# Tail of the FFN-down stage: second-half sum of squares, RMS factor, residual add and output stores

A Trainium2 kernel in raw Bass, reviewed for correctness before it was run.

## The reference

~~~python
import jax, jax.numpy as jnp
from jax import lax
import numpy as np
D_MODEL = 2048
BATCH = 1
SEQ = 512
DEPTH = 1
GRID_W = 64
CTX_LEN = 256
D_MIX = D_MODEL
D_FOURIER = D_MIX // 2
N_FOURIER_GROUPS = 4
FOURIER_GROUP = D_FOURIER // N_FOURIER_GROUPS
D_LRU = D_MIX - D_FOURIER
N_LRU_HEADS = 8
LRU_HEAD = D_LRU // N_LRU_HEADS
LRU_CONV = 4
LRU_C = 8.0
D_FF = 5632
FFN_CONV = 3
N_MOD = 6
EPS = 1e-6
POS_BASE = 10000.0
kernel_name = "hybrid_fourier_rglru_dit_block"
def rms_norm(x, g):
    xf = x.astype(jnp.float32)
    y = xf * lax.rsqrt(jnp.mean(xf * xf, axis=-1, keepdims=True) + EPS)
    return (y * g.astype(jnp.float32)).astype(x.dtype)
def depthwise_conv(x, w, b, left):
    k_w = w.shape[0]
    n = x.shape[1]
    xp = jnp.pad(x, ((0, 0), (left, k_w - 1 - left), (0, 0)))
    y = b
    for k in range(k_w):
        y = y + xp[:, k:k + n] * w[k]
    return y
def grid_pos_embed(n_tokens, dtype):
    rows = n_tokens // GRID_W
    row = jnp.repeat(jnp.arange(rows, dtype=jnp.float32), GRID_W)
    col = jnp.tile(jnp.arange(GRID_W, dtype=jnp.float32), rows)
    quarter = D_MODEL // 4
    freqs = POS_BASE ** (-jnp.arange(quarter, dtype=jnp.float32) / quarter)
    def enc(p):
        ang = p[:, None] * freqs[None, :]
        return jnp.concatenate([jnp.sin(ang), jnp.cos(ang)], axis=-1)
    return jnp.concatenate([enc(row), enc(col)], axis=-1).astype(dtype)
def modulation(cond, w_ada, b_ada):
    m = jax.nn.silu(cond) @ w_ada + b_ada
    return [t[:, None, :] for t in jnp.split(m, N_MOD, axis=-1)]
def modulate(h, shift, scale):
    return h * (1 + scale) + shift
def mixer_inputs(h, w_in, conv_w, conv_b):
    proj = h @ w_in
    u_f, u_x, u_g = jnp.split(proj, [D_FOURIER, D_FOURIER + D_LRU], axis=-1)
    x_c = depthwise_conv(u_x, conv_w, conv_b, LRU_CONV // 2)
    return u_f, x_c, u_g
def lru_coeffs(x_c, w_a, b_a, w_x, b_x, lam):
    bsz, n, _ = x_c.shape
    xh = x_c.reshape(bsz, n, N_LRU_HEADS, LRU_HEAD)
    r = jax.nn.sigmoid((jnp.einsum('blhi,hij->blhj', xh, w_a).reshape(bsz, n, D_LRU) + b_a).astype(jnp.float32))
    i = jax.nn.sigmoid((jnp.einsum('blhi,hij->blhj', xh, w_x).reshape(bsz, n, D_LRU) + b_x).astype(jnp.float32))
    log_a = LRU_C * r * jax.nn.log_sigmoid(lam.astype(jnp.float32))
    a = jnp.exp(log_a)
    inp = jnp.sqrt(-jnp.expm1(2.0 * log_a)) * i * x_c.astype(jnp.float32)
    return a, inp
def linear_scan(a, b, h0, reverse):
    if h0 is not None:
        if reverse:
            b = b.at[:, -1].add(a[:, -1] * h0)
        else:
            b = b.at[:, 0].add(a[:, 0] * h0)
    def combine(e1, e2):
        a1, b1 = e1
        a2, b2 = e2
        return a1 * a2, a2 * b1 + b2
    _, h = lax.associative_scan(combine, (a, b), reverse=reverse, axis=1)
    return h
def bi_rglru(x_c, w_a, b_a, w_x, b_x, lam, h0_fwd, h0_bwd):
    a_f, i_f = lru_coeffs(x_c, w_a[0], b_a[0], w_x[0], b_x[0], lam[0])
    h_f = linear_scan(a_f, i_f, h0_fwd, reverse=False)
    a_b, i_b = lru_coeffs(x_c, w_a[1], b_a[1], w_x[1], b_x[1], lam[1])
    h_b = linear_scan(a_b, i_b, h0_bwd, reverse=True)
    return h_f, h_b
def fourier_mix(u_f, w_f, b_f):
    bsz, n, _ = u_f.shape
    ug = u_f.reshape(bsz, n, N_FOURIER_GROUPS, FOURIER_GROUP).astype(jnp.float32)
    f = jnp.fft.fft2(ug, axes=(1, 3), norm="ortho").real.astype(u_f.dtype)
    y = jnp.einsum('blgc,gcd->blgd', f, w_f).reshape(bsz, n, D_FOURIER)
    return y + b_f
def mixer_output(u_f, h_f, h_b, u_g, w_f, b_f, w_out):
    y_fourier = fourier_mix(u_f, w_f, b_f)
    y_lru = (h_f + h_b).astype(u_g.dtype) * jax.nn.gelu(u_g, approximate=True)
    return jnp.concatenate([y_fourier, y_lru], axis=-1) @ w_out
def conv_ffn(h, w_up, conv_w, conv_b, w_down):
    up = depthwise_conv(h @ w_up, conv_w, conv_b, FFN_CONV // 2)
    g, v = jnp.split(up, 2, axis=-1)
    return (jax.nn.gelu(g, approximate=True) * v) @ w_down
def setup_inputs(seed: int = 0) -> dict:
    key = jax.random.key(seed)
    ks = jax.random.split(key, 32)
    f32 = jnp.float32
    nrm = lambda k, shape, s: jax.random.normal(k, shape, f32) * s
    u = jax.random.uniform(ks[16], (DEPTH, 2, D_LRU), f32, 0.9, 0.999)
    a_base = u ** (1.0 / LRU_C)
    lam = jnp.log(a_base) - jnp.log1p(-a_base)
    return {
        "x": nrm(ks[0], (BATCH, SEQ, D_MODEL), 1.0),
        "c": nrm(ks[1], (BATCH, D_MODEL), 1.0),
        "ctx": nrm(ks[2], (BATCH, CTX_LEN, D_MODEL), 1.0),
        "c_ctx": nrm(ks[3], (D_MODEL,), 1.0),
        "w_ada": nrm(ks[4], (DEPTH, D_MODEL, N_MOD * D_MODEL), 0.5 * D_MODEL ** -0.5),
        "b_ada": nrm(ks[5], (DEPTH, N_MOD * D_MODEL), 0.01),
        "g_mix_pre": 1.0 + nrm(ks[6], (DEPTH, D_MODEL), 0.02),
        "g_mix_post": 1.0 + nrm(ks[7], (DEPTH, D_MODEL), 0.02),
        "g_ffn_pre": 1.0 + nrm(ks[8], (DEPTH, D_MODEL), 0.02),
        "g_ffn_post": 1.0 + nrm(ks[9], (DEPTH, D_MODEL), 0.02),
        "w_in": nrm(ks[10], (DEPTH, D_MODEL, D_FOURIER + 2 * D_LRU), D_MODEL ** -0.5),
        "conv_lru_w": nrm(ks[11], (DEPTH, LRU_CONV, D_LRU), LRU_CONV ** -0.5),
        "conv_lru_b": nrm(ks[12], (DEPTH, D_LRU), 0.01),
        "w_rec_gate": nrm(ks[13], (DEPTH, 2, N_LRU_HEADS, LRU_HEAD, LRU_HEAD), LRU_HEAD ** -0.5),
        "b_rec_gate": nrm(ks[14], (DEPTH, 2, D_LRU), 0.01),
        "w_in_gate": nrm(ks[15], (DEPTH, 2, N_LRU_HEADS, LRU_HEAD, LRU_HEAD), LRU_HEAD ** -0.5),
        "b_in_gate": nrm(ks[17], (DEPTH, 2, D_LRU), 0.01),
        "lru_lambda": lam,
        "w_fourier": nrm(ks[18], (DEPTH, N_FOURIER_GROUPS, FOURIER_GROUP, FOURIER_GROUP), FOURIER_GROUP ** -0.5),
        "b_fourier": nrm(ks[19], (DEPTH, D_FOURIER), 0.01),
        "w_out": nrm(ks[20], (DEPTH, D_MIX, D_MODEL), D_MIX ** -0.5),
        "w_up": nrm(ks[21], (DEPTH, D_MODEL, 2 * D_FF), D_MODEL ** -0.5),
        "conv_ffn_w": nrm(ks[22], (DEPTH, FFN_CONV, 2 * D_FF), FFN_CONV ** -0.5),
        "conv_ffn_b": nrm(ks[23], (DEPTH, 2 * D_FF), 0.01),
        "w_down": nrm(ks[24], (DEPTH, D_FF, D_MODEL), D_FF ** -0.5),
    }
def reference(x, c, ctx, c_ctx, w_ada, b_ada, g_mix_pre, g_mix_post, g_ffn_pre, g_ffn_post,
              w_in, conv_lru_w, conv_lru_b, w_rec_gate, b_rec_gate, w_in_gate, b_in_gate,
              lru_lambda, w_fourier, b_fourier, w_out, w_up, conv_ffn_w, conv_ffn_b, w_down):
    n_lat = x.shape[1]
    x = x + grid_pos_embed(n_lat, x.dtype)[None]
    for l in range(DEPTH):
        last = l == DEPTH - 1
        sh1, sc1, gt1, sh2, sc2, gt2 = modulation(c, w_ada[l], b_ada[l])
        csh1, csc1, cgt1, csh2, csc2, cgt2 = modulation(c_ctx[None], w_ada[l], b_ada[l])
        lru_p = (w_rec_gate[l], b_rec_gate[l], w_in_gate[l], b_in_gate[l], lru_lambda[l])
        hc = modulate(rms_norm(ctx, g_mix_pre[l]), csh1, csc1)
        uf_c, xc_c, ug_c = mixer_inputs(hc, w_in[l], conv_lru_w[l], conv_lru_b[l])
        hf_c, hb_c = bi_rglru(xc_c, *lru_p, None, None)
        hx = modulate(rms_norm(x, g_mix_pre[l]), sh1, sc1)
        uf_x, xc_x, ug_x = mixer_inputs(hx, w_in[l], conv_lru_w[l], conv_lru_b[l])
        hf_x, hb_x = bi_rglru(xc_x, *lru_p, hf_c[:, -1], hb_c[:, 0])
        y_x = mixer_output(uf_x, hf_x, hb_x, ug_x, w_fourier[l], b_fourier[l], w_out[l])
        x = x + gt1 * rms_norm(y_x, g_mix_post[l])
        hx2 = modulate(rms_norm(x, g_ffn_pre[l]), sh2, sc2)
        x = x + gt2 * rms_norm(conv_ffn(hx2, w_up[l], conv_ffn_w[l], conv_ffn_b[l], w_down[l]), g_ffn_post[l])
        if not last:
            y_c = mixer_output(uf_c, hf_c, hb_c, ug_c, w_fourier[l], b_fourier[l], w_out[l])
            ctx = ctx + cgt1 * rms_norm(y_c, g_mix_post[l])
            hc2 = modulate(rms_norm(ctx, g_ffn_pre[l]), csh2, csc2)
            ctx = ctx + cgt2 * rms_norm(conv_ffn(hc2, w_up[l], conv_ffn_w[l], conv_ffn_b[l], w_down[l]), g_ffn_post[l])
    return x
_drawn_inputs = setup_inputs
def setup_inputs(seed=0):
    import zlib
    import numpy as np
    out = dict(_drawn_inputs(seed))
    spreads = {}
    factors = {'ctx': 5.817,
     'b_ada': 4.136,
     'g_mix_pre': 7.998,
     'g_mix_post': 8.0,
     'g_ffn_pre': 24.392,
     'g_ffn_post': 31.977,
     'conv_lru_b': 8.0,
     'b_rec_gate': 64.0,
     'b_in_gate': 64.0,
     'b_fourier': 64.0,
     'conv_ffn_b': 49.079}
    for name, (base, spread) in spreads.items():
        noise = np.random.default_rng([zlib.crc32(name.encode()), seed]).standard_normal(out[name].shape)
        drawn = base * np.exp(spread * noise) if base else spread * noise
        out[name] = __import__('jax').numpy.asarray(drawn.astype(out[name].dtype))
    for name, factor in factors.items():
        out[name] = (out[name] * factor).astype(out[name].dtype)
    return out
~~~

## The kernel before

This version passed the check below.

Parts that the change does not touch are left out, as marked.

~~~python
from contextlib import ExitStack
import numpy as np
import concourse.bass as bass
from concourse import mybir
F32 = mybir.dt.float32
F32R = mybir.dt.float32r
ALU = mybir.AluOpType
ACT = mybir.ActivationFunctionType
ds = bass.ds
P = 128
D = 2048
KT = D // P
L = 512
C = 256
GRID = 64
HEADS = 8
GROUPS = 4
GW = 256
FT = 5632 // P
CH = 4
NCH = FT // CH
UNIT = 8 * P
NFREQ = L // 2 + 2
EPS = 1e-6
RING = 5
SLOT0 = 8
UX, UG = {0: (0, 7), 1: (0, 7)}, {0: (0, 7), 1: (0, 7)}
# ... lines 28 to 30 left out
UF = [SLOT0 + 4 * 6 + 2 * n for n in range(2 * GROUPS)]
OUT_H = {}
# ... lines 33 to 36 left out
FIRST = 3
UP, DOWN = {}, {}
# ... lines 39 to 51 left out
UNITS = _n + KT // 2
KEPT = 4
H = L // 2
R0 = UP[1, 0]
WSUM = {}
for _c in range(1, NCH):
    for _p in range(CH):
        WSUM[UP[_c, _p] + 1], WSUM[UP[_c, _p] + 2] = 0, 1
NSUM = 3 * 2 * P
SLOT, BEFORE, TURN = [], [], []
for _n in range(UNITS):
    SLOT.append(_n % RING if _n < R0 else (R0 + 1 + (_n - R0) % 4) % RING)
    BEFORE.append(_n - (RING if _n < R0 else 4))
    TURN.append(SLOT.count(SLOT[-1]))
SUMS0 = R0 % RING
LAST = [(_m, 0, L) for _m in range(4)] + [(_m, 0, H) for _m in range(4, KT)] + [(_m, H, L) for _m in range(4, KT)]
SPLIT = KT
DOWN_TILE = {DOWN[_c] + _u: KT * _c + 2 * _u + 2 for _c in range(NCH) for _u in range(KT // 2)}
COUNT = {}
for _n in range(UNITS):
    COUNT[_n] = _n + 1 - sum(_d <= _n for _d in DOWN_TILE)
AFTER_OUT = {0: (), 1: (), 2: (OUT_H[4][1],), 3: OUT_H[5]}
for _m in range(4, KT):
    AFTER_OUT[_m] = (OUT_H[_m][0] + 4, OUT_H[_m][0] + 5)
AFTER_OUT[KT - 2] = (FFN0, FFN0 + 1)
AFTER_OUT[KT - 1] = (FFN0 + 2,)
NADA = 8
A0UNITS = KT // 2
A0SLOTS = 12
ASLOTS = 3
ACOL = 1024
COLS = (0, 1, 2, 4, 3, 6, 7)
STRIPS = 5
EARLY = 8
STRIPS_AT = {OUT_H[4][1]: (0, 1)}
for _i in range(2, EARLY):
    STRIPS_AT[OUT_H[_i + 5][0]] = (_i,)
FFN_ADA = 5
ADA_RING = []
# ... lines 91 to 96 left out
CROSS_AT = ((), (), (), (), (0, 1), (2, 3), (4, 5), (6, 7), (8,), (9,), (10,), (11,), (12,), (13,), (14,), ())
ADA_SLOT = (4, 4, 4, 4, 0, 4, 4, 4)
ADA_FREE = (0, 1, 2, 0, 3, 5, 6)
SUM_AFTER = {7: 2, 11: 3}
TAKE_AT = {8: 2, 12: 3}
ADA_OUT = (0, 0, 1, 2, 3, 3, 3, 4, 4, 4, 4, 3, 3, 3, 2, 0)
ADA_LOAD = (44, 47, 54, 62, 70)
ADA_CHUNKS = range(8)
FFN_SUM = {4: 5, 8: 6}
PAR = {}
NPAR = 0
# ... lines 108 to 112 left out
LATE = {}
NCONV = NLATE = 0
for _name, _n in (("ffn_conv_w", 3 * 2 * FT), ("ffn_conv_b", 2 * FT), ("row_pos", 8 * (L // GRID)), ("col_pos", 8 * GRID)):
    LATE[_name] = (NLATE, _n)
    NLATE += _n
    if _name == "ffn_conv_b":
        NCONV = NLATE
NPOS = NLATE - NCONV
class Chain:
    def __init__(self, eng, sem):
        self.eng, self.sem, self.k = eng, sem, 0
    def step(self, ins):
        ins.then_inc(self.sem, 1)
        self.k += 1
    def wait(self):
        self.eng.wait_ge(self.sem, self.k)
def build(nc, x1_d, x_t, ctx_t, par_d, late_d, stream, ada0, adabg, gates_d, tabs_d, wf_d, out_t):
    ctx = ExitStack()
    with ctx:
        def sem(name):
            return ctx.enter_context(nc.semaphore(name))
        def sbuf(stack, name, shape, dt=F32, side=None):
            return stack.enter_context(nc.sbuf_tensor(name, shape, dt, side=side))
# ... lines 136 to 151 left out
        w_hi = sbuf(ctx, "w_hi", [P, RING, UNIT], F32R)
        def pcol(name, a=0, n=None):
            at, width = PAR[name]
            return par[:, ds(at + a, width if n is None else n)]
        def lcol(t, name, a=0, n=None, first=0):
            at, width = LATE[name]
            return t[:, ds(at + a - first, width if n is None else n)]
        def tile(t, k, a=0, b=L):
            return t[:, ds(k * L + a, b - a)]
        ones, ident, pick, quarters = pcol("ones"), pcol("ident"), pcol("pick"), pcol("quarters")
# ... lines 162 to 219 left out
            sq1 = sbuf(s, "sq1", [P, 2, L])
            ss1 = sbuf(s, "ss1", [P, L])
            ss_z = sbuf(s, "ss_z", [P, L])
            ss_xz = sbuf(s, "ss_xz", [P, L])
            prod = sbuf(s, "prod", [P, L])
            ada_acc1 = sbuf(s, "ada_acc1", [P, ACOL])
        mixer.close()
        with ExitStack() as s:
            sbuf(s, "late_kept", [P, NCONV])
            sums1_hi = sbuf(s, "sums1_hi", [P, NSUM], F32R)
            cg = sbuf(s, "cg", [P, 2, L])
            cv = sbuf(s, "cv", [P, L])
            act_hi = sbuf(s, "act_hi", [P, CH, L], F32R)
            act_lo = sbuf(s, "act_lo", [P, CH, L], F32R)
        ss2 = up_sum[:, 0:L]
        fin.close()
        def raw_unit(n):
            if n < UNITS - KEPT:
                return w_raw[:, SLOT[n], :]
            i = n - UNITS + KEPT
            return x0[:, 2 * i:2 * i + 2, :].rearrange("p k l -> p (k l)")
        def hi_unit(n):
            if n < UNITS - KEPT:
                return w_hi[:, SLOT[n], :]
            i = n - UNITS + KEPT
            return h_hi[:, 2 * i:2 * i + 2, :].rearrange("p k l -> p (k l)")
        def lo_unit(n):
            if n < UNITS - KEPT:
                return w_lo[:, SLOT[n], :]
            i = n - UNITS + KEPT
            return h_lo[:, 2 * i:2 * i + 2, :].rearrange("p k l -> p (k l)")
        def sums_of(n):
            if WSUM[n]:
                return sums1_raw[:, :], sums1_hi[:, :], sums1_lo[:, :]
            return w_raw[:, SUMS0, 0:NSUM], w_hi[:, SUMS0, 0:NSUM], w_lo[:, SUMS0, 0:NSUM]
        def x1_back(k):
            return (late_raw if k < KT // 2 else x0)[:, KT // 2 + k % 8, :]
        def first_of_two(x):
            return x.rearrange("p (q two) l -> p q two l", two=2)[:, :, 0, H:L]
        def ada_raw(s):
            return ada_raw0[:, :] if s == 0 else ada_raw12[:, s - 1, :]
        def sq_home(k):
            if k % 6 < 2:
                return sq0[:, k % 6, :]
            home = ada_raw0 if k % 6 < 4 else ada_acc0
            return home[:, ds(k % 2 * L, L)]
        def csq_home(k):
            return csq0[:, k % 4, :] if k % 4 < 2 else sq0[:, 1, ds(k % 2 * C, C)]
        def strip_raw(i):
            if i < EARLY:
                return acc[:, ds((12 + 2 * (i % 2)) * L, 2 * L)]
            first = KT // 2 + 2 * ((i - EARLY) % 4)
            half_of = x0 if i < EARLY + 4 else late_raw
# ... lines 273 to 275 left out
        bank = [ctx.enter_context(nc.psum_tensor(f"bank{i}", [P, 512], F32)) for i in range(8)]
# ... lines 277 to 308 left out
        gelu_done, gates_read, exp_done, gap_done, root_done, scan_done, head_done = (
            sem(n) for n in ("gelu_done", "gates_read", "exp_done", "gap_done", "root_done", "scan_done", "head_done"))
        chan_in, tok_in, wf_in = sem("chan_in"), sem("tok_in"), sem("wf_in")
        chan_hi_done, chan_lo_done, tok_hi_done, tok_lo_done, wf_hi_done, wf_lo_done = (
            sem(n) for n in ("chan_hi_done", "chan_lo_done", "tok_hi_done", "tok_lo_done", "wf_hi_done", "wf_lo_done"))
        uf_copied, eo_done, eo_rounded, eo_split = (sem(n) for n in ("uf_copied", "eo_done", "eo_rounded", "eo_split"))
        m_done, m_rounded, m_split = sem("m_done"), sem("m_rounded"), sem("m_split")
        nyq_done, nyq_read = sem("nyq_done"), sem("nyq_read")
        p_done, p_rounded, p_split = sem("p_done"), sem("p_rounded"), sem("p_split")
        yf_done, yf_read = sem("yf_done"), sem("yf_read")
        yc_rounded, yc_ready, y_copied = sem("yc_rounded"), sem("yc_ready"), sem("y_copied")
        h2_pre, h2_rounded, h2_ready = (sem(n) for n in ("h2_pre", "h2_rounded", "h2_ready"))
        seed_g, seed_v, conv_g, conv_v = sem("seed_g"), sem("seed_v"), sem("conv_g"), sem("conv_v")
        ffn_gelu, ffn_prod, ffn_round, ffn_split = (sem(n) for n in ("ffn_gelu", "ffn_prod", "ffn_round", "ffn_split"))
        tail_scaled, out_pool = sem("tail_scaled"), sem("out_pool")
        down_added, out_ready, stored = sem("down_added"), sem("out_ready"), sem("stored")
        def raw_sem(n):
            return (raw_in[SLOT[n]], 16 * TURN[n]) if n < UNITS - KEPT else (kept_in[n - UNITS + KEPT], 16)
        def used(n):
            if n in DOWN_TILE:
                return down_done, DOWN_TILE[n]
            return unit_used, COUNT[n]
        def positions(x, tables, k, n):
            first = NCONV if tables is pos0 else 0
            piece = x[:, k:k + n, :].rearrange("p k (r c) -> p k r c", c=GRID)
            if k < KT // 2:
                rows = L // GRID
                pos = lcol(tables, "row_pos", rows * k, rows * n, first).rearrange("p (k r o) -> p k r o", k=n, o=1)
            else:
                pos = lcol(tables, "col_pos", GRID * (k - KT // 2), GRID * n, first).rearrange("p (k o c) -> p k o c", k=n, o=1)
            return piece, piece, pos.broadcast_to([P, n, L // GRID, GRID])
# ... lines 340 to 342 left out
        UG_BANK = [1, 6, 1, 1, 1, 1, 1, 1]
        UF_BANK = [0, 1, 3, 2, 4, 0, 1, 3]
        M_BANK, P_BANK, Y_BANK = (6, 7), (5, 2), ((5, 2), (6, 7))
        OUT_BANK = (0, 1, 3, 4)
# ... lines 347 to 349 left out
        def _(sp):
            def load_unit(n):
                if n >= UNITS - KEPT:
                    sp.wait_ge(*used(DOWN[NCH - 1] - 1))
                elif BEFORE[n] >= 0:
                    sp.wait_ge(*used(BEFORE[n]))
                sp.dma_start(raw_unit(n), stream[n]).then_inc(raw_sem(n)[0], 16)
            def load_a0(u):
                if u >= A0SLOTS:
                    sp.wait_ge(a0_used, u - A0SLOTS + 1)
                sp.dma_start(ada0_raw[:, u % A0SLOTS, :], ada0[u]).then_inc(a0_in[u % A0SLOTS], 16)
            sp.dma_start(x0[:, 0:4, :], x_t[:, 0:4, :]).then_inc(x_in[0], 16)
            sp.dma_start(pos0[:, :], late_d[:, NCONV:NLATE]).then_inc(pos_in, 16)
            sp.dma_start(par[:, :], par_d).then_inc(par_in, 16)
            for i in range(1, 4):
                sp.dma_start(x0[:, 4 * i:4 * i + 4, :], x_t[:, 4 * i:4 * i + 4, :]).then_inc(x_in[i], 16)
            for i in range(2):
                sp.dma_start(c0[:, 8 * i:8 * i + 8, :], ctx_t[:, 8 * i:8 * i + 8, :]).then_inc(c_in[i], 16)
            for u in range(NADA * A0UNITS):
                load_a0(u)
# ... lines 370 to 373 left out
            for h in range(HEADS):
                if h > 0:
                    sp.wait_ge(gates_done, 2 * h)
                sp.dma_start(g_raw[:, :], gates_d[h]).then_inc(gate_in, 16)
                for n in range(SLOT0 + 4 * h + 4, SLOT0 + 4 * h + 8):
                    load_unit(n)
            def load_strip(i):
                if i > 1:
                    sp.wait_ge(strip_used, i - 1)
                sp.dma_start(strip_raw(i), adabg[STRIPS * KT + i]).then_inc(strip_in[i % 2], 16)
            def load_late_strips():
                sp.wait_ge(*used(OUT_H[KT - 1][1]))
                for i, half_of in enumerate((x0, late_raw)):
                    at = STRIPS * KT + EARLY + 4 * i
                    sp.dma_start(half_of[:, KT // 2:KT, :].rearrange("p (i k) l -> p i (k l)", k=2),
                                 adabg[at:at + 4].rearrange("i p c -> p i c")).then_inc(strip_late[i], 16)
            for n in range(SLOT0 + 4 * HEADS + 4, UNITS):
                load_unit(n)
                if n in STRIPS_AT:
                    if n == OUT_H[4][1]:
                        sp.wait_ge(yc_ready, KT)
                    for i in STRIPS_AT[n]:
                        load_strip(i)
                if n == FFN0 + 3:
                    load_late_strips()
                if n - FFN0 in (6, 8, 9, 11):
                    i = (6, 8, 9, 11).index(n - FFN0)
                    sp.wait_ge(h2_pre, 4 * i + 4)
                    sp.dma_start(x1_d[:, 4 * i:4 * i + 4, :], x1[:, 4 * i:4 * i + 4, :]).then_inc(x1_kept, 16)
            sp.wait_ge(x1_kept, 16 * 4)
            for i, half_of in enumerate((late_raw, x0)):
                sp.dma_start(half_of[:, KT // 2:KT, :], x1_d[:, 8 * i:8 * i + 8, :]).then_inc(x1_in_again, 16)
            for i in range(2 * KT):
                k, at = i % KT, i // KT * H
                if i < KT:
                    sp.wait_ge(out_pool, i + 1)
                else:
                    sp.wait_ge(out_ready, i - KT + 1)
                sp.dma_start(out_t[:, k, at:at + H], x1_back(k)[:, at:at + H]).then_inc(stored, 16)
            sp.wait_ge(stored, 16 * 2 * KT)
        @block.gpsimd
        def _(pool):
            def load_ada(first, stop):
                for q in range(first, stop):
                    slot, _, before = ADA_RING[q]
                    if before >= 0:
                        pool.wait_ge(ada_eaten, before + 1)
                    if q == FFN_ADA * KT:
                        pool.wait_ge(ada_eaten, q)
                    pool.dma_start(ada_raw(slot), adabg[COLS[q // KT] * KT + q % KT]).then_inc(ada_in[slot], 16)
            def load_wf(g):
                pool.wait_ge(m_done, g)
                pool.dma_start(wf_raw[:, :, :], wf_d[g]).then_inc(wf_in, 16)
            pool.wait_ge(turned, NADA)
            pool.wait_ge(mod_made, NADA)
# ... lines 429 to 448 left out
            load_ada(ADA_LOAD[4], len(COLS) * KT)
            pool.wait_ge(x1_in_again, 32)
            for k in range(KT):
                pool.wait_ge(tail_scaled, k + 1)
                x = x1_back(k)[:, 0:H]
                nc.gpsimd.tensor_tensor(x, x, tile(acc, k, 0, H), ALU.add).then_inc(out_pool, 1)
        @block.scalar
        def _(act):
            chain = Chain(act, act_chain)
            a = nc.scalar
            def hi(*units):
                for n in units:
                    act.wait_ge(*raw_sem(n))
                    if n in WSUM:
                        act.wait_ge(blocks_summed, sum(u <= n for u in WSUM))
                        a.activation(hi_unit(n), raw_unit(n), ACT.Copy)
                        raw, high, _ = sums_of(n)
                        a.activation(high, raw, ACT.Copy).then_inc(hi_done, 1)
                    else:
                        a.activation(hi_unit(n), raw_unit(n), ACT.Copy).then_inc(hi_done, 1)
            def square(dst, src, n, fewer=0):
                if n > 1:
                    act.wait_ge(sq_added, n - 1 + fewer)
                a.activation(dst, src, ACT.Square).then_inc(sq_done, 1)
            def std(b, rms):
                a.activation(rms, b[:, 0:rms.shape[-1]], ACT.Sqrt, bias=eps[:, :], scale=1.0 / D).then_inc(std_done, 1)
            act.wait_ge(par_in, 16)
            a.activation(csil[:, :], pcol("cond"), ACT.Sigmoid).then_inc(csig_done, 1)
            chain.step(a.activation(decay[:, 0, :], pcol("lam"), ACT.Abs))
            chain.wait()
            a.activation(decay[:, 1, :], decay[:, 0, :], ACT.Exp, scale=-1.0).then_inc(exp_lam, 1)
            act.wait_ge(csil_done, 2)
            a.activation(tot[:, 20:24], pcol("ones", 0, 4), ACT.Sqrt)
            for k in range(KT):
                act.wait_ge(x_posed, k // 4 + 1)
                if k >= 12:
                    act.wait_ge(sq_added, 8 + 2 * ((k - 12) // 2))
                elif k >= 6:
                    act.wait_ge(sq_added, k - 5)
                a.activation(sq_home(k), x0[:, k, :], ACT.Square).then_inc(sq_done, 1)
            def square_c(k):
                if k % 8 == 0:
# ... lines 491 to 493 left out
                elif k > 1:
                    act.wait_ge(sq_added, KT - 2)
                a.activation(csq_home(k), c0[:, k, :], ACT.Square).then_inc(csq_done, 1)
            for k in range(3):
                square_c(k)
            act.wait_ge(sq_added, KT)
            std(bank[0], ss_x[:, :])
            a.activation(sq0[:, 0, :], bank[0][:, :], ACT.Copy).then_inc(x_total, 1)
            for k in range(3, KT):
                square_c(k)
            act.wait_ge(csq_added, KT)
            std(bank[1], ss_c[:, :])
            def copy_rows(c):
                act.wait_ge(a0_used, A0UNITS * (c + 1))
                if c > 0:
                    act.wait_ge(turned, c)
                a.activation(ada_rows[:, :], bank[5][:, 0:2 * P], ACT.Copy).then_inc(rows_copied, 1)
            def round_h(c):
                for k in range(2 * c, 2 * c + 2):
                    act.wait_ge(h_pre, 2 * k + 1)
                    a.activation(h_hi[:, k, :], x0[:, k, :], ACT.Identity, bias=mod_x[:, k:k + 1]).then_inc(h_rounded, 1)
                    act.wait_ge(h_pre, 2 * k + 2)
                    a.activation(hc_hi[:, k, :], c0[:, k, :], ACT.Identity, bias=mod_c[:, k:k + 1]).then_inc(h_rounded, 1)
# ... lines 517 to 678 left out
            def out_tile(m):
                act.wait_ge(*used(OUT_H[m][1]))
                b = bank[OUT_BANK[m % 4]]
                if m == KT - 1:
                    a.activation(tile(acc, m), b[:, :], ACT.Copy).then_inc(y_copied, 1)
                square(sq1[:, 0, :], b[:, :], KT + 2 * m)
                if m > 0:
                    act.wait_ge(sq_added, KT + 2 * m)
                a.activation(sq1[:, 1, :], b[:, :], ACT.Square, scale=gain_y[:, m:m + 1]).then_inc(sq_done, 1)
                if m < KT - 1:
                    a.activation(tile(acc, m), b[:, :], ACT.Copy).then_inc(y_copied, 1)
            act.wait_ge(yc_ready, KT)
            act.wait_ge(z_scale, 1)
# ... lines 692 to 694 left out
            act.wait_ge(sums_y, 1)
            a.activation(tot[:, 4:8], bank[7][:, 0:4], ACT.Sqrt, bias=eps[:, :], scale=1.0 / D).then_inc(std_done, 1)
            act.wait_ge(x1_total, 1)
            a.activation(tot[:, 12:16], tot[:, 8:12], ACT.Sqrt, bias=eps[:, :], scale=1.0 / D).then_inc(std_done, 1)
            act.wait_ge(late_in, 16)
            for k in range(KT):
                shift = mod_x[:, 3 * KT + k:3 * KT + k + 1]
                act.wait_ge(h2_pre, k + 1)
                a.activation(h_hi[:, k, :], tile(acc, k), ACT.Identity, bias=shift).then_inc(h2_rounded, 1)
                hi(*AFTER_H2.get(k, ()))
                if k == 3:
                    act.wait_ge(strip_used, KT)
                    a.activation(ada_acc1[:, 0:2 * P], bank[2][:, 0:2 * P], ACT.Copy).then_inc(strip_copied, 1)
            def seed(src, dst, at, done):
                a.activation(dst, src, ACT.Identity, bias=lcol(late_par, "ffn_conv_b", at, 1),
                             scale=lcol(late_par, "ffn_conv_w", at * 3 + 1, 1)).then_inc(done, 1)
            def round_act(q):
                a.activation(act_hi[:, q, :], cg[:, q % 2, :], ACT.Copy).then_inc(ffn_round, 1)
            for q in range(4):
                act.wait_ge(t_made, q + 1)
                a.activation(t_hi[:, q, :], t_raw[:, q, :], ACT.Copy).then_inc(t_rounded, 1)
            def round_of(n):
                act.wait_ge(ffn_prod, n + 1)
# ... lines 718 to 736 left out
            def gelu_of(n):
                act.wait_ge(conv_g, n + 1)
                a.activation(cg[:, n % 2, :], cg[:, n % 2, :], ACT.Gelu_apprx_tanh).then_inc(ffn_gelu, 1)
            for n in range(FIRST):
                u = FFN0 + 3 * FIRST + n
# ... lines 742 to 750 left out
            a.activation(first_of_two(h_hi[:, KT // 2:KT, :]), first_of_two(acc[:, KT // 2 * L:KT * L].rearrange("p (k l) -> p k l", l=L)),
                         ACT.Copy).then_inc(t_rounded, 1)
            hi(R0 + 1, R0 + 2)
            seeds_of(CH - 1)
            gelu_of(CH - 1)
            def copy_first(n):
                act.wait_ge(*used(UP[n // CH, n % CH] + 2))
                act.wait_ge(conv_v, n)
                a.activation(up_sum[:, 0:H], bank[UP_BANK(n)[2]][:, 0:H], ACT.Copy).then_inc(first_copied, 1)
            for c in range(1, NCH):
                for p in range(CH):
                    n, u = c * CH + p, UP[c, p]
                    if p != 1 and n > CH:
                        seeds_of(n - 1)
                        gelu_of(n - 1)
                    hi(u + 3)
                    round_of(n - 1)
                    hi(u + 4, u + 5)
                    copy_first(n)
                    hi(u + 6)
                    if p == 0:
                        seeds_of(n)
                        d = DOWN[c - 1]
                        hi(d + 3)
                        gelu_of(n)
                        hi(*range(d + 4, d + 11))
            def tail_root(half):
                act.wait_ge(totals, half + 1)
                a.activation(tot[:, 2 * half:2 * half + 2], bank[4 + half][:, 0:2], ACT.Sqrt, bias=eps[:, :], scale=1.0 / D).then_inc(std_done, 1)
            c = NCH - 1
            seeds_of(FT - 1)
            hi(DOWN[c] + 3)
            gelu_of(FT - 1)
            act.wait_ge(ffn_prod, FT)
            round_act(CH - 1)
            act.wait_ge(ffn_split, FT)
            hi(*range(DOWN[c] + 4, UNITS))
            for i, (m, a0, a1) in enumerate(LAST):
                act.wait_ge(down_added, c * KT + i + 1)
                square(cg[:, i % 2, 0:a1 - a0], tile(acc, m, a0, a1), i + 3 * KT, -2)
                if i == SPLIT + 1:
                    tail_root(0)
            tail_root(1)
        @block.tensor
        def _(pe):
            t = nc.tensor
            def three(out, w, w_l, v, v_l, start, stop):
                t.matmul(out, w, v, start=start, stop=False)
                t.matmul(out, w, v_l, start=False, stop=False)
                return t.matmul(out, w_l, v, start=False, stop=stop)
            def block_of(n, j):
                return hi_unit(n)[:, P * j:P * j + P], lo_unit(n)[:, P * j:P * j + P]
            pe.wait_ge(csil_done, 2)
            for k in range(6):
                pe.wait_ge(sq_done, k + 1)
                t.matmul(bank[0][:, :], ones, sq_home(k), start=k == 0, stop=False).then_inc(sq_added, 1)
            for i in range(5):
                pe.wait_ge(sq_paired, i + 1)
                t.matmul(bank[0][:, :], ones, sq_home(7 + 2 * i), start=False, stop=i == 4).then_inc(sq_added, 2)
            def ada_unit(u):
                i, slot = u % A0UNITS, u % A0SLOTS
# ... lines 812 to 826 left out
            def add_c(k):
                pe.wait_ge(csq_done, k + 1)
                t.matmul(bank[1][:, 0:C], ones, csq_home(k), start=k == 0, stop=k == KT - 1).then_inc(csq_added, 1)
            for k in range(8):
                add_c(k)
# ... lines 832 to 840 left out
            for u in range(2, A0UNITS):
                ada_unit(u)
            pe.wait_ge(std_done, 2)
            pe.wait_ge(x_kept, 1)
            def gates_of_two(k):
# ... lines 846 to 881 left out
            inputs_of_two(KT - 1)
            def half(out, n, which):
                pe.wait_ge(lo_done, n + 1)
                for j in range(8):
# ... lines 886 to 1120 left out
            for kg in range(1, 4):
                for pair in range(FIRST):
                    first_pairs(kg, (pair,))
            def four_tiles(n, kg, b, first, last):
                pe.wait_ge(lo_done, n + 1)
                for j in range(4):
# ... lines 1127 to 1158 left out
            def up_pair(c, p):
# ... lines 1160 to 1163 left out
                elif p == 1:
                    pe.wait_ge(down_added, (c - 1) * KT + KT - 2)
                else:
                    pe.wait_ge(sum_v, n - 1 - CH)
                four_tiles(u, 0, b, 0, KT // 2 - 1)
                if p == 1:
                    pe.wait_ge(down_added, c * KT)
                for w in range(2):
                    seven_products(u + 1 + w, w, b)
                four_tiles(u + 3, 1, b, 0, KT // 2 - 1)
            def down(c):
# ... lines 1175 to 1177 left out
                for m in range(KT):
# ... lines 1179 to 1181 left out
                    if m >= 4:
                        pe.wait_ge(down_added, c * KT + m - 3)
                    if m == 3 and c in FFN_SUM:
                        pe.wait_ge(ada_read, FFN_SUM[c] + 1)
# ... lines 1186 to 1189 left out
            for i, kg in enumerate((2, 3, 0, 1)):
                four_tiles(UP[0, 3] + i, kg, UP_BANK(3), KT // 2, KT // 2 - 1)
            for c in range(1, NCH):
                for p in range(CH):
                    up_pair(c, p)
                    if p == 0:
                        down(c - 1)
            c = NCH - 1
            def last_down(i, ks):
                m, a0, a1 = LAST[i]
                for k in ks:
                    mm = three(bank[m % 4][:, 0:a1 - a0], *block_of(DOWN[c] + m // 2, CH * (m % 2) + k), act_hi[:, k, a0:a1],
                               act_lo[:, k, a0:a1], k == 0, k == CH - 1)
                if k == CH - 1:
                    mm.then_inc(down_done, 1)
            def tail_totals(half):
                pe.wait_ge(sq_added, 3 * KT - 2 + (len(LAST) if half else SPLIT))
                for j in range(2):
                    at = half * H + P * j
                    mm = t.matmul(bank[4 + half][:, j:j + 1], ss2[:, at:at + P], ones[:, 0:1], start=True, stop=True)
                mm.then_inc(totals, 1)
            def tail_spread(half):
                pe.wait_ge(diag_made, 3 + half)
                t.matmul(bank[6 + half][:, 0:H], ones, cv[:, half * H:half * H + H], start=True, stop=True).then_inc(spread, 1)
            pe.wait_ge(ffn_split, FT - 1)
            pe.wait_ge(sum_v, FT - 1 - CH)
            for i in range(4):
                pe.wait_ge(lo_done, DOWN[c] + i // 2 + 1)
                last_down(i, range(CH - 1))
            pe.wait_ge(ffn_split, FT)
            for i in range(4):
                last_down(i, (CH - 1,))
            for i in range(4, len(LAST)):
                if i < KT:
                    pe.wait_ge(lo_done, DOWN[c] + i // 2 + 1)
                pe.wait_ge(down_added, c * KT + i - 3)
                last_down(i, range(CH))
                if i == SPLIT + 1:
                    tail_totals(0)
                if i == SPLIT + 4:
                    tail_spread(0)
            tail_totals(1)
            tail_spread(1)
        @block.vector
        def _(dve):
            chain = Chain(dve, dve_chain)
            v = nc.vector
            def lo(*units):
                for n in units:
                    dve.wait_ge(hi_done, n + 1)
                    if n in WSUM:
                        v.tensor_tensor(lo_unit(n), raw_unit(n), hi_unit(n).bitcast(F32), ALU.subtract)
                        raw, high, low = sums_of(n)
                        v.tensor_tensor(low, raw, high.bitcast(F32), ALU.subtract).then_inc(lo_done, 1)
                    else:
                        v.tensor_tensor(lo_unit(n), raw_unit(n), hi_unit(n).bitcast(F32), ALU.subtract).then_inc(lo_done, 1)
            def add_square(ss, sq, n, first=False, fewer=0):
                dve.wait_ge(sq_done, n + 1)
                if first:
                    v.tensor_copy(ss, sq).then_inc(sq_added, 1)
                else:
                    dve.wait_ge(sq_added, n + fewer)
                    v.tensor_tensor(ss, ss, sq, ALU.add).then_inc(sq_added, 1)
            def inverse_rms(n, rms):
                dve.wait_ge(std_done, n + 1)
                v.reciprocal(rms, rms).then_inc(rms_done, 1)
                dve.wait_ge(rms_done, n + 1)
            eaten = 0
            def eat_ada(blocks):
                nonlocal eaten
                for _i in range(blocks):
# ... lines 1261 to 1265 left out
                    if k == 0:
                        if ADA_FREE[n]:
                            dve.wait_ge(ada_summed, ADA_FREE[n])
                        v.tensor_scalar(dst, ada_raw(s), scale, None, ALU.mult).then_inc(ada_eaten, 1)
                    else:
                        dve.wait_ge(ada_eaten, q)
                        v.scalar_tensor_tensor(dst, ada_raw(s), scale, dst, ALU.mult, ALU.add).then_inc(ada_eaten, 1)
                    eaten += 1
            def take_ada(n, b, col=0):
# ... lines 1275 to 1283 left out
            for k in range(0, KT, 4):
                dve.wait_ge(x_in[k // 4], 16)
                v.tensor_tensor(*positions(x0, pos0, k, 4), ALU.add).then_inc(x_posed, 1)
            for k in range(7, KT, 2):
                dve.wait_ge(sq_done, k + 1)
                v.tensor_tensor(sq_home(k), sq_home(k), sq_home(k - 1), ALU.add).then_inc(sq_paired, 1)
            inverse_rms(0, ss_x[:, :])
            dve.wait_ge(totals0, 1)
            v.tensor_copy(tot[:, 0:4], bank[3][:, 0:4]).then_inc(x_kept, 1)
            lo(0)
            inverse_rms(1, ss_c[:, :])
# ... lines 1295 to 1710 left out
            def pair_sums(n):
                alone_g, alone_v = (bank[i] for i in UP_BANK(n)[:2])
                dve.wait_ge(*used(UP[n // CH, n % CH] + 3))
                chain.wait()
                v.tensor_tensor(up_sum[:, 0:L], up_sum[:, 0:L], alone_g[:, :], ALU.add).then_inc(sum_g, 1)
                v.tensor_tensor(up_sum[:, L:2 * L], up_sum[:, L:2 * L], alone_v[:, :], ALU.add).then_inc(sum_v, 1)
            def add_down(c, m):
                dve.wait_ge(down_done, c * KT + m + 1)
                if c == 0:
                    v.tensor_copy(tile(acc, m), bank[4 + m % 4][:, :]).then_inc(down_added, 1)
                else:
                    v.tensor_tensor(tile(acc, m), tile(acc, m), bank[4 + m % 4][:, :], ALU.add).then_inc(down_added, 1)
            for n in range(FIRST):
                u = FFN0 + 3 * FIRST + n
# ... lines 1725 to 1778 left out
                        lo(d + 9)
            assert eaten == len(COLS) * KT
            chain.step(v.tensor_tensor(gain_d, mod_x[:, 5 * KT:6 * KT], pcol("g_ffn_post"), ALU.mult))
            c = NCH - 1
            pair_sums(FT - 1)
            convolve_pair(FT - 1)
            lo(DOWN[c] + 3)
            multiply(FT - 1)
            split_act(FT - 1, CH - 1)
            def add_last(i):
                m, a0, a1 = LAST[i]
                dve.wait_ge(down_done, c * KT + i + 1)
                v.tensor_tensor(tile(acc, m, a0, a1), tile(acc, m, a0, a1), bank[m % 4][:, 0:a1 - a0], ALU.add).then_inc(down_added, 1)
            def last_square(i):
                _, a0, a1 = LAST[i]
                add_square(ss2[:, a0:a1], cg[:, i % 2, 0:a1 - a0], i + 3 * KT, first=(i == 0), fewer=-2)
            def tail_factor(half):
                rms = tot[:, 2 * half:2 * half + 2]
                inverse_rms(4 + half, rms)
                for j in range(2):
                    at = half * H + P * j
                    ins = v.tensor_scalar(cv[:, at:at + P], ident, tot[:, 2 * half + j:2 * half + j + 1], None, ALU.mult)
                ins.then_inc(diag_made, 1)
            def scale(half, ks):
                at = half * H
                dve.wait_ge(spread, 3 + half)
                for k in ks:
                    piece = tile(acc, k, at, at + H)
                    v.scalar_tensor_tensor(piece, piece, gain_d[:, k:k + 1], bank[6 + half][:, 0:H], ALU.mult, ALU.mult).then_inc(tail_scaled, 1)
            for i in range(len(LAST)):
                add_last(i)
                if i > 0:
                    last_square(i - 1)
                if i < KEPT:
                    lo(DOWN[c] + 4 + i)
                if i == SPLIT + 2:
                    tail_factor(0)
                    chain.wait()
                if i > SPLIT + 4:
                    j = 2 * (i - SPLIT - 5)
                    scale(0, (j, j + 1))
            last_square(len(LAST) - 1)
            scale(0, (14,))
            tail_factor(1)
            scale(0, (15,))
            dve.wait_ge(x1_in_again, 32)
            for k in range(KT):
                scale(1, (k,))
                dve.wait_ge(tail_scaled, KT + k + 1)
                x = x1_back(k)[:, H:L]
                v.tensor_tensor(x, x, tile(acc, k, H, L), ALU.add).then_inc(out_ready, 1)
def dft_tables():
    j, c = np.arange(GW)[:, None], np.arange(GW)[None, :]
    turn = 2 * np.pi * ((j * c) % GW) / GW
    scale = 1 / np.sqrt(L * GW)
    n, k = np.arange(L // 2)[:, None], np.arange(NFREQ)[None, :]
    turn_tok = 2 * np.pi * ((n * k) % L) / L
    sines = np.sin(turn_tok)
    sines[(2 * n * k) % L == 0] = 0.0
    out = np.zeros((4, P, 2 * NFREQ), np.float32)
    for t, table in enumerate((np.cos(turn) * scale, np.sin(turn) * scale, np.cos(turn_tok), sines)):
        width = 2 * table.shape[1]
# ... lines 1841 to 1854 left out
def kernel(**inputs):
# ... lines 1856 to 1922 left out
    args = [nc.dram_tensor(n, val.shape, F32, kind="ExternalInput").ap() for n, val in arrays.items()]
    out = nc.dram_tensor("out_t", (P, KT, L), F32, kind="ExternalOutput").ap()
    kept = nc.dram_tensor("x1_kept_d", (P, KT, L), F32, kind="Internal").ap()
# ... lines 1926 to 1930 left out
~~~

## The change

The change shortens the end of the kernel, where the second half of the tokens is normalised, scaled, added to the kept residual and stored. Squares of the second half are collected in pairs of tiles. The tensor engine finishes their sum with a `ones` matmul that leaves the total on every partition, so no diagonal and spread step is needed there. For twelve of the sixteen tiles the residual add moves to PSUM: identity matmuls put down x1 early, then add the scaled result, and the scalar engine copies two tiles at a time back for one store. The vector engine keeps the last four tiles.

~~~diff
--- before.py
+++ after.py
@@ -65,8 +65,10 @@
     TURN.append(SLOT.count(SLOT[-1]))
 SUMS0 = R0 % RING
 LAST = [(_m, 0, L) for _m in range(4)] + [(_m, 0, H) for _m in range(4, KT)] + [(_m, H, L) for _m in range(4, KT)]
 SPLIT = KT
+SUM_BANK = (4, 0, 1, 2, 3, 6)
+BY_PE = 2 * len(SUM_BANK)
 DOWN_TILE = {DOWN[_c] + _u: KT * _c + 2 * _u + 2 for _c in range(NCH) for _u in range(KT // 2)}
 COUNT = {}
 for _n in range(UNITS):
     COUNT[_n] = _n + 1 - sum(_d <= _n for _d in DOWN_TILE)
@@ -231,8 +233,9 @@
             cv = sbuf(s, "cv", [P, L])
             act_hi = sbuf(s, "act_hi", [P, CH, L], F32R)
             act_lo = sbuf(s, "act_lo", [P, CH, L], F32R)
         ss2 = up_sum[:, 0:L]
+        ss_last = up_sum[:, L:2 * L]
         fin.close()
         def raw_unit(n):
             if n < UNITS - KEPT:
                 return w_raw[:, SLOT[n], :]
@@ -253,8 +256,16 @@
                 return sums1_raw[:, :], sums1_hi[:, :], sums1_lo[:, :]
             return w_raw[:, SUMS0, 0:NSUM], w_hi[:, SUMS0, 0:NSUM], w_lo[:, SUMS0, 0:NSUM]
         def x1_back(k):
             return (late_raw if k < KT // 2 else x0)[:, KT // 2 + k % 8, :]
+        def x1_two(k):
+            at = KT // 2 + k % 8
+            return (late_raw if k < KT // 2 else x0)[:, at:at + 2, H:L]
+        def last_square_home(i):
+            _, a0, a1 = LAST[i]
+            if i < SPLIT:
+                return cg[:, i % 2, 0:a1 - a0]
+            return cg[:, (i - SPLIT) // 2 % 2, ds(i % 2 * H, H)]
         def first_of_two(x):
             return x.rearrange("p (q two) l -> p q two l", two=2)[:, :, 0, H:L]
         def ada_raw(s):
             return ada_raw0[:, :] if s == 0 else ada_raw12[:, s - 1, :]
@@ -320,8 +331,9 @@
         h2_pre, h2_rounded, h2_ready = (sem(n) for n in ("h2_pre", "h2_rounded", "h2_ready"))
         seed_g, seed_v, conv_g, conv_v = sem("seed_g"), sem("seed_v"), sem("conv_g"), sem("conv_v")
         ffn_gelu, ffn_prod, ffn_round, ffn_split = (sem(n) for n in ("ffn_gelu", "ffn_prod", "ffn_round", "ffn_split"))
         tail_scaled, out_pool = sem("tail_scaled"), sem("out_pool")
+        x1_summed, out_copied = sem("x1_summed"), sem("out_copied")
         down_added, out_ready, stored = sem("down_added"), sem("out_ready"), sem("stored")
         def raw_sem(n):
             return (raw_in[SLOT[n]], 16 * TURN[n]) if n < UNITS - KEPT else (kept_in[n - UNITS + KEPT], 16)
         def used(n):
@@ -402,16 +414,26 @@
                     sp.dma_start(x1_d[:, 4 * i:4 * i + 4, :], x1[:, 4 * i:4 * i + 4, :]).then_inc(x1_kept, 16)
             sp.wait_ge(x1_kept, 16 * 4)
             for i, half_of in enumerate((late_raw, x0)):
                 sp.dma_start(half_of[:, KT // 2:KT, :], x1_d[:, 8 * i:8 * i + 8, :]).then_inc(x1_in_again, 16)
-            for i in range(2 * KT):
-                k, at = i % KT, i // KT * H
-                if i < KT:
-                    sp.wait_ge(out_pool, i + 1)
-                else:
-                    sp.wait_ge(out_ready, i - KT + 1)
-                sp.dma_start(out_t[:, k, at:at + H], x1_back(k)[:, at:at + H]).then_inc(stored, 16)
-            sp.wait_ge(stored, 16 * 2 * KT)
+            for k in range(KT):
+                sp.wait_ge(out_pool, k + 1)
+                sp.dma_start(out_t[:, k, 0:H], x1_back(k)[:, 0:H]).then_inc(stored, 16)
+            def store_two(i):
+                sp.wait_ge(out_copied, i + 1)
+                sp.dma_start(out_t[:, 2 * i:2 * i + 2, H:L], x1_two(2 * i)).then_inc(stored, 16)
+            def store_one(k):
+                sp.wait_ge(out_ready, k - BY_PE + 1)
+                sp.dma_start(out_t[:, k, H:L], x1_back(k)[:, H:L]).then_inc(stored, 16)
+            for i in range(4):
+                store_two(i)
+            store_one(12)
+            store_one(13)
+            store_two(4)
+            store_one(14)
+            store_two(5)
+            store_one(15)
+            sp.wait_ge(stored, 16 * (KT + len(SUM_BANK) + KT - BY_PE))
         @block.gpsimd
         def _(pool):
             def load_ada(first, stop):
                 for q in range(first, stop):
@@ -775,9 +797,10 @@
                         gelu_of(n)
                         hi(*range(d + 4, d + 11))
             def tail_root(half):
                 act.wait_ge(totals, half + 1)
-                a.activation(tot[:, 2 * half:2 * half + 2], bank[4 + half][:, 0:2], ACT.Sqrt, bias=eps[:, :], scale=1.0 / D).then_inc(std_done, 1)
+                rms, b = (cv[:, H:L], bank[5][:, 0:H]) if half else (tot[:, 0:2], bank[4][:, 0:2])
+                a.activation(rms, b, ACT.Sqrt, bias=eps[:, :], scale=1.0 / D).then_inc(std_done, 1)
             c = NCH - 1
             seeds_of(FT - 1)
             hi(DOWN[c] + 3)
             gelu_of(FT - 1)
@@ -786,12 +809,19 @@
             act.wait_ge(ffn_split, FT)
             hi(*range(DOWN[c] + 4, UNITS))
             for i, (m, a0, a1) in enumerate(LAST):
                 act.wait_ge(down_added, c * KT + i + 1)
-                square(cg[:, i % 2, 0:a1 - a0], tile(acc, m, a0, a1), i + 3 * KT, -2)
+                if i < SPLIT:
+                    square(last_square_home(i), tile(acc, m, a0, a1), i + 3 * KT, -2)
+                else:
+                    act.wait_ge(sq_added, 3 * KT + (13, 14, 15, 15, 16, 17)[(i - SPLIT) // 2])
+                    a.activation(last_square_home(i), tile(acc, m, a0, a1), ACT.Square).then_inc(sq_done, 1)
                 if i == SPLIT + 1:
                     tail_root(0)
             tail_root(1)
+            for i, b in enumerate(SUM_BANK):
+                act.wait_ge(x1_summed, i + 1)
+                a.activation(x1_two(2 * i), bank[b][:, :].rearrange("p (k l) -> p k l", k=2), ACT.Copy).then_inc(out_copied, 1)
         @block.tensor
         def _(pe):
             t = nc.tensor
             def three(out, w, w_l, v, v_l, start, stop):
@@ -1201,17 +1231,42 @@
                     mm = three(bank[m % 4][:, 0:a1 - a0], *block_of(DOWN[c] + m // 2, CH * (m % 2) + k), act_hi[:, k, a0:a1],
                                act_lo[:, k, a0:a1], k == 0, k == CH - 1)
                 if k == CH - 1:
                     mm.then_inc(down_done, 1)
-            def tail_totals(half):
-                pe.wait_ge(sq_added, 3 * KT - 2 + (len(LAST) if half else SPLIT))
+            def tail_totals():
+                pe.wait_ge(sq_added, 3 * KT - 2 + SPLIT)
                 for j in range(2):
-                    at = half * H + P * j
-                    mm = t.matmul(bank[4 + half][:, j:j + 1], ss2[:, at:at + P], ones[:, 0:1], start=True, stop=True)
+                    mm = t.matmul(bank[4][:, j:j + 1], ss2[:, ds(P * j, P)], ones[:, 0:1], start=True, stop=True)
                 mm.then_inc(totals, 1)
-            def tail_spread(half):
-                pe.wait_ge(diag_made, 3 + half)
-                t.matmul(bank[6 + half][:, 0:H], ones, cv[:, half * H:half * H + H], start=True, stop=True).then_inc(spread, 1)
+            def tail_spread():
+                pe.wait_ge(diag_made, 3)
+                t.matmul(bank[6][:, 0:H], ones, cv[:, 0:H], start=True, stop=True).then_inc(spread, 1)
+            def tail_last_totals():
+                pe.wait_ge(sq_added, 3 * KT + 18)
+                t.matmul(bank[5][:, 0:H], ones, ss2[:, H:L], start=True, stop=False)
+                t.matmul(bank[5][:, 0:H], ones, ss_last[:, 0:H], start=False, stop=False)
+                t.matmul(bank[5][:, 0:H], ones, ss_last[:, H:L], start=False, stop=False)
+                pe.wait_ge(sq_done, 3 * KT + len(LAST) - 1)
+                t.matmul(bank[5][:, 0:H], ones, last_square_home(len(LAST) - 2), start=False, stop=False)
+                pe.wait_ge(sq_done, 3 * KT + len(LAST))
+                t.matmul(bank[5][:, 0:H], ones, last_square_home(len(LAST) - 1), start=False, stop=True).then_inc(totals, 1)
+            def residual_first():
+                pe.wait_ge(x1_in_again, 32)
+                for i, b in enumerate(SUM_BANK):
+                    if b == 4:
+                        pe.wait_ge(std_done, 5)
+                    elif b == 6:
+                        pe.wait_ge(tail_scaled, KT)
+                    else:
+                        pe.wait_ge(down_added, NCH * KT + 8 + b + 1)
+                    t.matmul(bank[b][:, :], ident, x1_two(2 * i), start=True, stop=False)
+            def add_scaled():
+                for i, b in enumerate(SUM_BANK):
+                    for j in range(2):
+                        k = 2 * i + j
+                        pe.wait_ge(tail_scaled, KT + k + 1)
+                        mm = t.matmul(bank[b][:, ds(H * j, H)], ident, tile(acc, k, H, L), start=False, stop=j == 1)
+                    mm.then_inc(x1_summed, 1)
             pe.wait_ge(ffn_split, FT - 1)
             pe.wait_ge(sum_v, FT - 1 - CH)
             for i in range(4):
                 pe.wait_ge(lo_done, DOWN[c] + i // 2 + 1)
@@ -1224,13 +1279,14 @@
                     pe.wait_ge(lo_done, DOWN[c] + i // 2 + 1)
                 pe.wait_ge(down_added, c * KT + i - 3)
                 last_down(i, range(CH))
                 if i == SPLIT + 1:
-                    tail_totals(0)
+                    tail_totals()
                 if i == SPLIT + 4:
-                    tail_spread(0)
-            tail_totals(1)
-            tail_spread(1)
+                    tail_spread()
+            tail_last_totals()
+            residual_first()
+            add_scaled()
         @block.vector
         def _(dve):
             chain = Chain(dve, dve_chain)
             v = nc.vector
@@ -1790,40 +1846,48 @@
                 dve.wait_ge(down_done, c * KT + i + 1)
                 v.tensor_tensor(tile(acc, m, a0, a1), tile(acc, m, a0, a1), bank[m % 4][:, 0:a1 - a0], ALU.add).then_inc(down_added, 1)
             def last_square(i):
                 _, a0, a1 = LAST[i]
-                add_square(ss2[:, a0:a1], cg[:, i % 2, 0:a1 - a0], i + 3 * KT, first=(i == 0), fewer=-2)
-            def tail_factor(half):
-                rms = tot[:, 2 * half:2 * half + 2]
-                inverse_rms(4 + half, rms)
+                add_square(ss2[:, a0:a1], last_square_home(i), i + 3 * KT, first=(i == 0), fewer=-2)
+            def last_squares(pair):
+                dve.wait_ge(sq_done, 3 * KT + SPLIT + 2 * pair + 2)
+                if pair == 1:
+                    v.tensor_tensor(ss_last, cg[:, 0, :], cg[:, 1, :], ALU.add).then_inc(sq_added, 1)
+                else:
+                    dve.wait_ge(sq_added, 3 * KT + 13 + pair)
+                    v.tensor_tensor(ss_last, ss_last, cg[:, pair % 2, :], ALU.add).then_inc(sq_added, 1)
+            def tail_factor():
+                inverse_rms(4, tot[:, 0:2])
                 for j in range(2):
-                    at = half * H + P * j
-                    ins = v.tensor_scalar(cv[:, at:at + P], ident, tot[:, 2 * half + j:2 * half + j + 1], None, ALU.mult)
+                    ins = v.tensor_scalar(cv[:, ds(P * j, P)], ident, tot[:, j:j + 1], None, ALU.mult)
                 ins.then_inc(diag_made, 1)
             def scale(half, ks):
                 at = half * H
-                dve.wait_ge(spread, 3 + half)
+                if not half:
+                    dve.wait_ge(spread, 3)
+                factor = cv[:, H:L] if half else bank[6][:, 0:H]
                 for k in ks:
                     piece = tile(acc, k, at, at + H)
-                    v.scalar_tensor_tensor(piece, piece, gain_d[:, k:k + 1], bank[6 + half][:, 0:H], ALU.mult, ALU.mult).then_inc(tail_scaled, 1)
+                    v.scalar_tensor_tensor(piece, piece, gain_d[:, k:k + 1], factor, ALU.mult, ALU.mult).then_inc(tail_scaled, 1)
             for i in range(len(LAST)):
                 add_last(i)
-                if i > 0:
+                if 0 < i <= SPLIT:
                     last_square(i - 1)
+                if i in (SPLIT + 4, SPLIT + 6, SPLIT + 8, SPLIT + 10):
+                    last_squares((i - SPLIT) // 2 - 1)
                 if i < KEPT:
                     lo(DOWN[c] + 4 + i)
                 if i == SPLIT + 2:
-                    tail_factor(0)
+                    tail_factor()
                     chain.wait()
                 if i > SPLIT + 4:
                     j = 2 * (i - SPLIT - 5)
                     scale(0, (j, j + 1))
-            last_square(len(LAST) - 1)
-            scale(0, (14,))
-            tail_factor(1)
-            scale(0, (15,))
+            scale(0, (14, 15))
+            inverse_rms(5, cv[:, H:L])
             dve.wait_ge(x1_in_again, 32)
-            for k in range(KT):
+            scale(1, range(BY_PE))
+            for k in range(BY_PE, KT):
                 scale(1, (k,))
                 dve.wait_ge(tail_scaled, KT + k + 1)
                 x = x1_back(k)[:, H:L]
                 v.tensor_tensor(x, x, tile(acc, k, H, L), ALU.add).then_inc(out_ready, 1)
~~~

## The check

The check is the build for the chip, then a run in the instruction-level simulator with its race detector on. The run must end, and the outputs must be finite and agree with the reference within bounds. The ways it can end:

A. it passes
B. a data race: two accesses to the same memory (SBUF, PSUM or DRAM) that nothing orders, a PSUM bank conflict among them
C. a semaphore race: a wait that different increments can meet, or an increment or clear that is not ordered with a wait and can change what the wait sees
D. deadlock or hang: instructions wait on each other for ever, whether the build finds the cycle, the simulator stops, or the run times out
E. NaN or inf turns up in an output or on the way
F. wrong values: finite, but they differ from the reference by more than the check allows
G. a read of memory that was never written or still holds another tile's data, or an access out of bounds
H. the build refuses the kernel: no space, an operand or instruction that the hardware rules do not allow, or a check of the builder such as low-precision accumulation
I. the chip stops the program with an error

## The review, before the run

The constants are KT=16, H=256, `len(LAST)`=28, SPLIT=16 and BY_PE=12. `sq_added` enters the tail at 46 (3·KT−2) and `sq_done` at 48.

**Square buffers (`cg`).** `last_square(0..15)` runs for i=1..16 and brings `sq_added` to 62, which is 3·KT+14. `last_squares` runs at i=20, 22, 24, 26 for pairs 1 to 4 and gives 63, 64, 65, 66.

The scalar engine's waits are 48+(13,14,15,15,16,17):
- Pair 0 rewrites `cg[:,0]` after `last_square(14)` (61). Pair 1 rewrites `cg[:,1]` after `last_square(15)` (62).
- Pairs 2 and 3 wait for 63, the add that read both slots.
- Pair 4 waits for 64 and pair 5 for 65, the adds that read their slots.

Pair p becomes readable at `sq_done` 48+16+2p+2, which matches the `last_squares` wait. No cycle appears: pair p is added at i=18+2p, and its squares need only adds that come earlier.

**Sum.** `ss2[:, H:L]` holds tiles 0 to 3. `ss_last` holds i=16..25, with even i in one half and odd i in the other. The matmuls add i=26 and 27 straight from `cg[:,1]`. That makes all sixteen tiles. PE waits for `sq_added` 66 and `sq_done` 75 and 76, which are the final values. `ss_last` reuses the second half of `up_sum`; its first write follows the i=19 square, which is long after the last seeds and convolution.

**Factor.** The scalar engine writes `cv[:, H:L]` after `totals` 2, hence after the vector engine's last product read `cv`. The first half's diagonal lies in `cv[:, 0:H]`. `inverse_rms(5, ...)` waits for `std_done` 6 and then `rms_done` 6. Column H+n of `cv` is token H+n, which lines up with `tile(acc, k, H, L)`.

**PSUM banks.**
- Bank 5: the vector engine's earlier reads precede `sq_added` 66.
- Bank 4: `std_done` 5 follows the only late read, in `tail_root(0)`.
- Banks 0 to 3: the last user of bank b is i=24+b, whose add brings `down_added` to NCH·16+9+b. That equals `NCH * KT + 8 + b + 1`.
- Bank 6: `tail_scaled` 16 follows every first-half `scale`.

Each residual bank opens with `start=True` over all 512 columns. Two matmuls without start then add into its halves, and the second one stops. No other start touches the bank in between, so the written bits hold and the sum accumulates. The PSUM page of the Trainium skill makes the bank the zero region, which is the granularity used here.

**Residual buffers.** `x1_two(2*i)` covers tiles 0 to 11, and the vector engine's own adds cover 12 to 15. Pool and the first-half stores touch only columns 0:H. The scalar copy overwrites `x1_two` after `x1_summed`, which PE raises after it has read the same bytes. PE has also waited for `x1_in_again` 32. The two-row pattern straddles Pool's columns, so safety needs byte-exact race tracking. The stores that passed earlier already interleave strided regions of `out_t`.

**Scaled tiles.** `add_scaled` waits for `KT + k + 1` on `tail_scaled`; the vector engine raises it in k order. Second-half scaling overwrites `acc` only after `std_done` 6, when all squares have been read.

**Stores.** There are 16 + 6 + 4 = 26, which matches the final wait. `out_ready` runs 1 to 4 against `k - BY_PE + 1`. No other engine waits on these stores, so SP's order cannot deadlock.

**Numerics.** The identity matmuls use F32 operands, not the rounded F32R ones, so the residual is not deliberately reduced in precision.

**Least trust.** `t.matmul(bank[b][:, :], ident, x1_two(2 * i), ...)` pairs a flat [128,512] output with a [128,2,256] moving operand. The scalar copy rearranges its bank to match; this matmul does not. The element counts agree at 512, so it fails only if the builder demands equal shapes. Nothing in the pages says that it does.

Chances: A 88%, B 3%, C 1%, D 1%, E 0.5%, F 1.5%, G 0.5%, H 4%, I 0.5%.

Forecast: A.

## The result

The version passed the check. It also gave the right result on a Trainium2 chip.

## Which parts matter

Each of these was run through the same check:

- the change without its part at lines 406 to 790 (from `for i in range(2 * KT):`) of the kernel before: deadlocked ("DeadlockException: Deadlock detected! / simulate(): machine quiescent with 58 timeline(s) still parked — deadlock: /   core 0 I-1215: parked on SemWait { wait: SyncWait { sync_type: semaphore, id: 249, ant_name: Some("tail_scaled"), wait_mode: sem_ge_imm, wait_value: Some(1), wait_reg: None }, receive_overhead_ns: 35 }")

## Why

**Square slots in `cg`.** This is the tightest counting. `sq_added` is 46 on entry to the tail, and `last_square(0..15)` brings it to 62. `last_squares` for pairs 1 to 4 then gives 63 to 66, in trips i=20, 22, 24 and 26 of the vector loop.

The scalar engine waits for `3 * KT + (13, 14, 15, 15, 16, 17)[(i - SPLIT) // 2]`, which is 61, 62, 63, 63, 64, 65. Each value is the add that last read the slot about to be overwritten. The table sits between two faults. With 14 in place of the first 15, pair 2 could overwrite `cg[:, 0, :]` before pair 1's add had read it. (The second 15 repeats a wait that the scalar engine has already passed for pair 2.) With 16 in place of the first 15, pair 2 would wait for the add that itself needs pair 2's squares.

**The run with a part left out.** Without lines 406 to 790 the scalar engine keeps the old `square(cg[:, i % 2, 0:a1 - a0], ..., i + 3 * KT, -2)`, while the vector engine adds by pairs. In code order:
- On the scalar engine, trip i=18 waits for `sq_added` 18+48−1−2 = 63, before it issues that square.
- On the vector engine, `last_squares(1)` in trip i=20 waits for `sq_done` 48+16+2+2 = 68, before the add that would make `sq_added` 63.
- 68 needs the squares of trips 18 and 19, so the scalar engine and the vector engine wait for each other.
- The first `scale` comes in trip i=21, so Pool's first `pool.wait_ge(tail_scaled, k + 1)` stays at 1.

The message prints that last wait, `tail_scaled` with value 1. The cycle behind it is counted from the code, not printed. The old store loop in that run would also have waited for `out_ready` up to 16, where the new vector code raises only 4.

**Residual in PSUM.** `residual_first` opens each bank with `start=True` over all 512 columns, and `add_scaled` adds two halves with `start=False`. Had `add_scaled` used `start=True`, x1 would have been overwritten in the half just written, and the bits of the whole bank cleared, so the other half's later add would overwrite x1 too. The Trainium skill's PSUM page gives the bank as the region cleared. This variant was not run.

**Reuse of banks.** Bank b of 0 to 3 is last used by trip i=24+b, whose add brings `down_added` to NCH·16+9+b. The wait is `NCH * KT + 8 + b + 1`, the same number. The order also follows from an earlier wait: `tail_last_totals`, ahead of it on PE, waits for `sq_done` 76, and the square of trip 27 waits for the last `down_added`. Bank 4 waits for `std_done` 5, after `tail_root(0)` has read it. Bank 6 waits for `tail_scaled` 16, after every first-half `scale`.

**Order of the late work on PE.** `tail_last_totals` comes before `residual_first`. Second-half scaling needs `std_done` 6, which needs `totals` 2. With the last totals placed after `add_scaled`, PE would wait for `tail_scaled` 17 ahead of the matmuls that allow it. This order was not run.

**Sum and factor.** `ss2[:, H:L]` holds tiles 0 to 3, `ss_last` holds trips 16 to 25, and trips 26 and 27 are read from `cg`. That is all sixteen tiles. The `ones` product leaves the total of each token on every partition, so `cv[:, H:L]` serves as the factor directly after `inverse_rms(5, cv[:, H:L])`.

**Stores.** 16 + 6 + 4 = 26 stores match the final wait.

**What is not settled.** The one run with a part left out bears on the link between the squares and their adds. No run removes a bank wait or alters a matmul flag, so those orderings rest on the counts and on the pass. The last reads of `up_sum[:, L:2 * L]` before it becomes `ss_last` lie partly in lines left out above.

## On a chip

The check counts a PSUM bank conflict as a data race, and this version passed it. On silicon, the Trainium skill's PSUM page says, two engines meeting in one bank and quadrant raise an error and can return wrong data. Here the version also gave the right result on a Trainium2 chip, which agrees with the pass for what was run. Nothing shown tells how many times it ran there or whether it became faster.

## The review in hindsight

The forecast was right. The deciding step was counting the scalar engine's waits against the pair adds: "Pairs 2 and 3 wait for 63, the add that read both slots", and after it "No cycle appears: pair p is added at i=18+2p, and its squares need only adds that come earlier." The run with a part left out breaks this link, along with the store loop and `tail_root`, and the cycle counted above lies on this link, so the risk was real and the count was the right way to close it.

The count of `down_added` for banks 0 to 3 and the check that no other start touches a bank were equally well grounded in lines of code.

The place given the least trust, the flat [128,512] output beside a [128,2,256] moving operand, proved harmless: the builder accepted it. The review was right to say that nothing in the pages forbids it.

One point was thinner than the rest: `ss_last` was called safe because its first write is "long after the last seeds and convolution", with no semaphore quoted. The conclusion held.

## What to carry to other kernels

When the consumer of a reused buffer goes from single items to pairs, recount the producer's waits at the same time: check that each, by itself or through an earlier wait on the same engine, reaches the add that last read the slot, and that none names an add that needs the item about to be written. The old per-item wait beside the new pair adds deadlocked here, and the tool's printed wait was on a third engine, far from the cycle. When a PSUM bank is reused as an accumulator, tie the opening matmul to the bank's last reader, and, until its sum is finished, give `start=True` to that matmul only in the quadrants it writes, since on trn2 it clears the written bits of the whole bank there.
